# A change to a kernel

A Trainium2 kernel in raw Bass. Each change is traced through the code before it is run; then its result is given, and at the end why.

## The inputs

From the reference program:

~~~python
D_MODEL = 1024
BATCH = 1
SEQ = 512
DEPTH = 2
DEC_BATCH = 8
DEC_SEQ = 4
PAST_LEN = 256
PAGE_SIZE = 128
HEAD_DIM = 64
N_HEADS_A = 6
N_KV_A = 2
N_HEADS_B = 6
N_IDX_HEADS = 4
IDX_DIM = 64
TOPK_MAX = 256
POOL_WINDOWS = (2, 4, 8, 16)
N_POOL_GROUPS = 4
POOL_GROUP_DIM = 64
POOL_STATE = 15
WIDTH_A = N_HEADS_A * HEAD_DIM
WIDTH_KV_A = N_KV_A * HEAD_DIM
WIDTH_B = N_HEADS_B * HEAD_DIM
WIDTH_C = N_POOL_GROUPS * POOL_GROUP_DIM
MIX_WIDTH = WIDTH_A + WIDTH_B + WIDTH_C
IN_SPLITS = (WIDTH_A, WIDTH_KV_A, WIDTH_KV_A, N_IDX_HEADS * IDX_DIM, IDX_DIM, N_IDX_HEADS, WIDTH_B, WIDTH_B, WIDTH_B, WIDTH_C)
IN_WIDTH = sum(IN_SPLITS)
D_FF = 2816
CONV_WIDTH = 3
PLE_DIM = 256
ROPE_THETA = 10000.0
Q_BLOCK = 128
EPS = 1e-6
kernel_name = 'hybrid_dsa_stickbreak_pool_decoder_step'
~~~

The reference program's inputs, by name, type and shape:

~~~text
x_prompt: float32 [1, 512, 1024]
x_sample: float32 [8, 4, 1024]
cache_a_k: float32 [2, 20, 128, 2, 64]
cache_a_v: float32 [2, 20, 128, 2, 64]
cache_idx_k: float32 [2, 20, 128, 64]
cache_b_k: float32 [2, 20, 128, 6, 64]
cache_b_v: float32 [2, 20, 128, 6, 64]
state_pool: float32 [2, 8, 15, 256]
state_conv: float32 [2, 8, 2, 2816]
page_table: int32 [8, 2]
p_prompt: float32 [2, 1, 512, 256]
p_sample: float32 [2, 8, 4, 256]
g_attn: float32 [2, 1024]
w_in: float32 [2, 1024, 2372]
g_q_a: float32 [2, 64]
g_k_a: float32 [2, 64]
w_pool: float32 [2, 4, 64, 64]
pool_scale: float32 [2, 256]
w_out: float32 [2, 1024, 1024]
g_ffn: float32 [2, 1024]
w_up: float32 [2, 1024, 5632]
conv_w: float32 [2, 3, 2816]
conv_b: float32 [2, 2816]
w_down: float32 [2, 2816, 1024]
g_ple: float32 [2, 1024]
w_ple_gate: float32 [2, 1024, 1024]
w_ple_proj: float32 [2, 256, 1024]
~~~

## The kernel

This version passes the check below. Parts that the changes do not touch are left out, as marked.

~~~python
from contextlib import ExitStack
import concourse.bass as bass
import numpy as np
from concourse import mybir
F32 = mybir.dt.float32
F32R = mybir.dt.float32r
BF16 = mybir.dt.bfloat16
I32 = mybir.dt.int32
ALU = mybir.AluOpType
ACT = mybir.ActivationFunctionType
AX = mybir.AxisListType
P = 128
D = 1024
KD = D // P
LAYERS = 2
TP = 512
NB = 8
NS = 4
TS = NB * NS
T = TP + TS
# ... lines 21 to 25 left out
HD = 64
DFF = 2816
KF = DFF // P
PLE = 256
# ... lines 30 to 36 stand in the diff
UNITS = 106
RAW, SPLIT = 4, 2
DOWN_K = [8, 8, 6]
# ... lines 40 to 44 left out
NEG = -1.0e30
KEYS_S = PAST + TS
ROUNDS = TOPK_P // 8
# ... lines 48 to 54 stand in the diff
NM = M_NEW + 2 * TS
V_ATTN, V_FFN, V_PLE, V_CW, V_CB, V_PS = 0, 8, 16, 24, 90, 112
# ... lines 57 to 63 stand in the diff
    a[:, C_ID:C_ID + P] = p == c
    a[:, C_NTRI:C_NTRI + P] = -(p >= c).astype(np.float32)
    a[:, C_NONE:C_NONE + P] = -1.0
    a[:, C_ONE:C_ONE + P] = 1.0 / D
    for m in range(2):
        for half in range(2):
            w = 2 ** (2 * m + half + 1)
            r = slice(64 * half, 64 * half + 64)
# ... lines 72 to 80 left out
    for t in range(TILES):
# ... lines 82 to 98 left out
class Steps:
    def __init__(self, layer, per_layer):
        self.n, self.base = 0, layer * per_layer
    def step(self):
        self.n += 1
        return 1
    def value(self, n=None):
        return self.base + (self.n if n is None else n)
def build(nc, t_in, t_out):
    ctx = ExitStack()
    with ctx:
# ... lines 110 to 130 left out
        V = sb("V", [P, TILES, 512], F32, att)
# ... lines 132 to 149 left out
        x_tok = sb("x_tok", [P, TILES, 512], F32, stage)
        r_tok = sb("r_tok", [P, TILES, 512], F32, stage)
        t1 = sb("t1", [P, 512], F32, stage)
        t2 = sb("t2", [P, 512], F32, stage)
        gains = sb("gains", [P, 2, HD], F32, stage)
        hstat = sb("hstat", [P, TILES, 8], F32, stage)
# ... lines 156 to 250 left out
        def sg(name, per=1):
            s = ctx.enter_context(nc.semaphore(name))
            per_layer[s.name] = per
            return s
        con_ld, page_ld, con_cast = sg("con_ld"), sg("page_ld"), sg("con_cast")
        x_ld = [sg(f"x_ld{t}") for t in range(TILES)]
# ... lines 257 to 263 left out
        n_zero, n_sq, n_add, n_ss, n_rec = sg("n_zero", 3), sg("n_sq", 24), sg("n_add", 21), sg("n_ss", 3), sg("n_rec", 3)
        a_hi, a_lo = sg("a_hi", 24), sg("a_lo", 24)
        p_mm, p_ev = sg("p_mm", 12), sg("p_ev", 15)
# ... lines 267 to 273 stand in the diff
        u_ev = sg("u_ev", 2)
        u_tr, ph_ev, u_zero = sg("u_tr", 2), sg("ph_ev", 1), sg("u_zero", 1)
        u_cp = sg("u_cp", 1)
# ... lines 277 to 280 left out
        i_mm, i_relu, i_sc, i_diag, sel_ok = sg("i_mm", 12), sg("i_relu", 12), sg("i_sc", 12), sg("i_diag", 3), sg("sel_ok", 3)
# ... lines 282 to 301 left out
        dve_step, act_step, pool_step = sg("dve_step", 0), sg("act_step", 0), sg("pool_step", 0)
# ... lines 303 to 307 left out
        def hold(eng):
            eng.sem_inc(held, 1)
        DOWN_BANK = [0, 4, 6, 4]
        SUM_BANK = [6, 6, 2]
        PP_BANK, PROJ_BANK = [2, 3, 1], [0, 4, 6]
        KEEP_BANK = [6, 7, 6, 7, 6, 7]
        def prob_of(u, n):
            return prob[:, 2 * (u % 3) + n, :] if u % 3 < 2 else prob_c[:, n, :]
        SOFT_BANK = [0, 6]
# ... lines 317 to 323 stand in the diff
            return ap2.rearrange("p (h n) -> p h n", h=2)
        def psh(b):
            return ps[:, b:b + 2, 0:HALF]
# ... lines 327 to 341 left out
        def unit_cols(u):
            u = u % UNITS
            if u < U_F:
                a, b = CHUNK[u // 4]
# ... lines 346 to 392 left out
        def _(sp):
# ... lines 394 to 399 left out
            for l in range(LAYERS):
                L = bass.ds(l, 1)
# ... lines 402 to 406 left out
            for l in range(LAYERS):
                L = bass.ds(l, 1)
                def at(s, n):
                    return l * per_layer[s.name] + n
                def load_unit(u, i=0, per_turn=0):
                    sp.wait_ge(w_lo, at(w_lo, u + i * per_turn + 1))
                    hold(sp)
                    L = bass.ds(l + u // UNITS, 1)
# ... lines 415 to 418 left out
                    if u < U_F:
                        a, b = CHUNK[u // 4]
                        src = [(raw[:, :].rearrange("p (k n) -> p k n", k=2)[:, :, 0:b - a],
                                t_in["w_in"][L, 2 * P * (u % 4):2 * P * (u % 4 + 1), a:b].rearrange("o (k p) n -> p (o k) n", p=P))]
                    elif u < U_OUT:
                        c = F_COL[u - U_F]
                        src = [(k8, t_in["w_in"][L, :, c:c + P].rearrange("o (k p) n -> p (o k) n", p=P))]
                    elif u < U_UP:
                        m = u - U_OUT
                        w = t_in["w_out"][L, :, m * P:m * P + P]
                        src = [(k8[HD * n:HD * n + HD, 0:3, :],
                                w[:, 3 * HD * n:3 * HD * (n + 1), :].rearrange("o (j p) n -> p (o j) n", p=HD)) for n in range(2)]
                        src.append((k8[:, 3:8, :], w[:, 3 * P:, :].rearrange("o (k p) n -> p (o k) n", p=P)))
                    elif u < U_DOWN:
                        f2, val = (u - U_UP) // 2, (u - U_UP) % 2
                        cols = bass.ds(i * (P * per_turn // 2) + (f2 * P + val * DFF), P)
                        src = [(k8, t_in["w_up"][L, :, cols].rearrange("o (k p) n -> p (o k) n", p=P))]
                    elif u < U_PROJ:
# ... lines 437 to 439 left out
                        src = [(k8[:, 0:nk, :], t_in["w_down"][L, D * part_:D * part_ + nk * P, cols].rearrange("o (k p) n -> p (o k) n", p=P))]
                    elif u < U_GATE:
                        q = u - U_PROJ
                        src = [(raw[:, :].rearrange("p (k n) -> p k n", k=2),
                                t_in["w_ple_proj"][L, :, 512 * q:512 * q + 512].rearrange("o (k p) n -> p (o k) n", p=P))]
                    else:
                        cols = slice(P * (u - U_GATE), P * (u - U_GATE) + P)
                        src = [(k8, t_in["w_ple_gate"][L, :, cols].rearrange("o (k p) n -> p (o k) n", p=P))]
# ... lines 448 to 541 left out
                sp.wait_ge(kv_out, at(kv_out, 10 * 16))
# ... lines 543 to 549 left out
            sp.wait_ge(y_out, 16 * TILES)
        @block.gpsimd
        def _(pool):
            for l in range(LAYERS):
                L = bass.ds(l, 1)
                steps = Steps(l, POOL_STEPS)
                def at(s, n):
                    return l * per_layer[s.name] + n
                def store(name, t, inner, src, landed):
                    if t < 4:
                        to = t_out[name + "_p"][L, 0, P * t:P * t + P].rearrange(f"o p {inner} -> (o p) {'(n d)' if inner == 'n d' else 'd'}")
                    else:
                        to = t_out[name + "_s"][L].rearrange(f"o b s {inner} -> (o b s) {'(n d)' if inner == 'n d' else 'd'}")
                    pool.dma_start(to, src[0:TOKW[t]]).then_inc(landed, 16)
# ... lines 564 to 567 left out
                def add_square(i, k):
# ... lines 569 to 574 left out
                    pool.tensor_tensor(of, of, a_tmp[:, k % 2, :], ALU.add).then_inc(n_add, 1)
# ... lines 576 to 586 left out
                pool.tensor_scalar(gains[:, 0, :], gains[:, 0, :], 0.125, None, ALU.mult).then_inc(pool_step, steps.step())
                pool.wait_ge(pool_step, steps.value())
                hold(pool)
                for g, out in ((0, rot_q), (1, rot_k)):
                    gn = gains[:, g, :].unsqueeze(1)
                    cs, sn = (dcon[:, d:d + TILES * HD].rearrange("p (t d) -> p t d", d=HD) for d in (D_COS, D_SIN))
                    pool.tensor_tensor(out[:, 0, :, :], cs, gn.to_broadcast([P, TILES, HD]), ALU.mult)
# ... lines 594 to 627 stand in the diff
                    if m:
                        pool.wait_ge(pooled_ok, at(pooled_ok, m))
# ... lines 630 to 637 left out
                    src = (up, us)
                    for s in range(2 * m + 2):
# ... lines 640 to 642 left out
                        rows = slice(HD, P) if keep_low else slice(0, P)
                        pool.tensor_tensor(dst[0][rows, 2 * sh - 1:], src[0][rows, 2 * sh - 1:], src[0][rows, sh - 1:UN - sh], ALU.add)
                        pool.tensor_tensor(dst[1][rows, :, 2 * sh - 1:], src[1][rows, :, 2 * sh - 1:], src[1][rows, :, sh - 1:19 - sh], ALU.add).then_inc(pool_step, steps.step())
                        pool.wait_ge(pool_step, steps.value())
                        hold(pool)
                        low, src = src, dst
                    for rows, s2 in ((slice(0, HD), low), (slice(HD, P), src)):
# ... lines 650 to 653 left out
                        pool.tensor_tensor(first16[rows, :], s2[0][rows, 15:31],
                                           con[rows, C_INV16 + 16 * m:C_INV16 + 16 * m + 16], ALU.mult).then_inc(pool_step, steps.step())
                        pool.wait_ge(pool_step, steps.value())
# ... lines 657 to 659 left out
                        ins = pool.tensor_tensor(pooled[rows, m, 0:16], first16[rows, :], up[rows, 15:31], ALU.subtract)
                    ins.then_inc(pooled_ok, 1)
# ... lines 662 to 675 left out
                pool.memset(qam[:], 0.0).then_inc(pool_step, steps.step())
                pool.wait_ge(pool_step, steps.value())
                hold(pool)
                for i in range(2):
                    rows = slice(HD * i, HD * i + HD)
                    for j in range(3):
# ... lines 682 to 684 left out
                        ins = pool.tensor_copy(qam[rows, :, r:r + NS], featT[rows, F_QA + j, TP:T].rearrange("p (b s) -> p b s", s=NS))
                ins.then_inc(d_qp, 1)
# ... lines 687 to 737 left out
        def _(act):
            for l in range(LAYERS):
                steps = Steps(l, ACT_STEPS)
                def at(s, n):
                    return l * per_layer[s.name] + n
                def copy(out, in_, scale=1.0):
                    return act.activation(out, in_, ACT.Copy, scale=scale)
                def split(u, i=0, per_turn=0):
                    n = u + i * per_turn
                    slot = raw_slot(l, u)
                    act.wait_ge(w_ld[slot], (per_turn // RAW * 16) * i + ld_value(l, u))
                    act.wait_ge(w_used, at(w_used, n + 1))
                    cols = unit_cols(u)
                    for a, b in cols:
                        ins = copy(w_H[u % SPLIT][:, a:b], w_raw[slot][:, a:b])
                    ins.then_inc(w_hi, 1)
                def norm_block(i, k):
                    act.wait_ge(h_new, at(h_new, 8 * i + k + 1))
                    copy(normed(i)[0][:, k, :], hT[:, k, :], gain(i, l, k)).then_inc(a_hi, 1)
                    if k >= 2:
                        act.wait_ge(n_add, at(n_add, 7 * i + k - 1))
                    act.activation(a_tmp[:, k % 2, :], hT[:, k, :], ACT.Square).then_inc(n_sq, 1)
                def inverse(out, mean_sq, scale=1.0):
                    act.activation(out, mean_sq, ACT.Ln, bias=eps, scale=scale).then_inc(act_step, steps.step())
                    act.wait_ge(act_step, steps.value())
                    return act.activation(out, out, ACT.Exp, scale=-0.5)
                def root(i):
# ... lines 765 to 768 left out
                    for out, mean_sq, e in rows:
                        ins = act.activation(out, mean_sq, ACT.Ln, bias=e)
                    ins.then_inc(act_step, steps.step())
                    act.wait_ge(act_step, steps.value())
                    for out, mean_sq, e in rows:
                        ins = act.activation(out, out, ACT.Exp, scale=-0.5)
                    ins.then_inc(n_rec, 1)
                if l == 0:
                    act.wait_ge(vec_tr, 1)
                    for q in range(LAYERS):
                        ins = copy(vecT[q][:, :], ps[:, 2 + q, 0:NV])
                    ins.then_inc(vec_ev, 1)
# ... lines 781 to 785 left out
                def relu(t, e0, e1):
                    for e in range(e0, e1):
                        n = 4 * (t - 1) + e
                        act.wait_ge(i_mm, at(i_mm, n + 1))
                        if n >= 2:
                            act.wait_ge(i_sc, at(i_sc, n - 1))
                        act.activation(relu_s[:, n % 2, 0:P * (t + 1)], ps[:, I_BANK[e % 2], 0:P * (t + 1)], ACT.Relu,
                                       scale=0.125).then_inc(i_relu, 1)
                def turned(c, t):
                    g, n = 5 * c + t, TOKW[t]
                    f0, nb = CH_BLOCKS[c]
                    act.wait_ge(t_mm, at(t_mm, g + 1))
                    copy(featT[:, f0:f0 + nb, P * t:P * t + n],
                         ps[:, 7, 0:nb * P].rearrange("p (b q) -> p b q", q=P)[:, :, 0:n]).then_inc(t_ev, 1)
                def leave(c, t):
                    n = TOKW[t]
                    if t < 4:
                        act.wait_ge(p_mm, at(p_mm, 4 * c + t + 1))
                    else:
                        act.wait_ge(w_used, at(w_used, 4 * c + 3 + SPLIT + 1))
                    src, r = ps[0:n, (5 * c + t) % 7, :], r_col[0:n, t:t + 1]
# ... lines 807 to 817 stand in the diff
                def part_copy(c):
                    w = CHUNK[c][1] - CHUNK[c][0]
                    act.wait_ge(q_dec, at(q_dec, 2 * c + 2))
                    copy(q_part[:, 0:w], ps[:, (5 * c + 4) % 7, 0:w]).then_inc(q_cp, 1)
                split(2)
                split(3)
# ... lines 824 to 870 stand in the diff
                    return steps.n
                def stick_ln(h, raised):
                    act.wait_ge(act_step, steps.value(raised))
# ... lines 874 to 879 left out
                def out_copy(q):
                    act.wait_ge(b_o, at(b_o, 2 * q + 2))
                    copy(o_raw[:, q, :], ps[:, 5, :]).then_inc(b_cp, 1)
                def keys_back(t):
                    act.wait_ge(bk_tr, at(bk_tr, t + 1))
                    copy(kb_tok[0:TOKW[t], t, :], ps[0:TOKW[t], 6 + t % 2, 0:384]).then_inc(bk_ev, 1)
                for q in range(3):
# ... lines 887 to 891 left out
                    split(U_F + 2 * q + 5)
                    if q == 0:
                        act.wait_ge(ak_out, at(ak_out, 5 * 16))
                        act.wait_ge(ix_out, at(ix_out, 5 * 16))
# ... lines 896 to 900 left out
                    else:
                        for p in range(2):
                            copy(aH[:, 3 + p, 0:TP], o_raw[:, p, :]).then_inc(b_hi, 1)
# ... lines 904 to 909 left out
                copy(aH[:, 5, 0:TP], ps[:, 5, :]).then_inc(b_hi, 1)
                keys_back(3)
                keys_back(4)
                def a_exp(u):
                    t, s = u // 3, u % 2
                    W = P * (t + 1)
# ... lines 916 to 922 left out
                def a_turned(u):
                    t, j = u // 3, u % 3
                    for n in range(2):
# ... lines 926 to 929 left out
                        copy(probT[:, 0:t + 1, n, j, :], ps[:, TURN_BANK[m % 3], 0:P * (t + 1)].rearrange("p (b q) -> p b q", q=P)).then_inc(pt_ev, 1)
                def a_hi_out(t):
                    act.wait_ge(o_mm, at(o_mm, t + 1))
                    copy(aH[:, 0:3, P * t:P * t + P], ps[:, 4, 0:384].rearrange("p (j q) -> p j q", q=P)).then_inc(o_hi, 1)
# ... lines 934 to 988 left out
                def ffn(slot, f, k, uo, i=0, per_turn=0):
# ... lines 990 to 992 left out
                    act.activation(Cv[:, slot, :], G[:, slot, 0:GW - 2], ACT.Identity, bias=vec_at(l, V_CB, f),
                                   scale=vec_at(l, V_CW, f)).then_inc(c_1, 1)
# ... lines 995 to 1004 left out
                def p_split():
                    act.wait_ge(pp_tr, at(pp_tr, 1))
                    for b in range(3):
                        nt = 2 if b < 2 else 1
                        src = ps[:, PP_BANK[b], 0:nt * 256].rearrange("p (t k q) -> p k t q", k=2, q=P)
                        if b < 2:
                            ins = copy(pH[:, :, 256 * b:256 * b + 256].rearrange("p k (t q) -> p k t q", q=P), src)
                        else:
                            ins = copy(pH[:, :, TP:T], ps[:, PP_BANK[b], 0:256].rearrange("p (k q) -> p k q", q=P)[:, :, 0:TS])
# ... lines 1014 to 1020 left out
                for q in range(2):
                    for mm in range(4):
# ... lines 1023 to 1027 left out
                        copy(halves(projT[:, m, :]), psh(PROJ_BANK[m % 3])).then_inc(pr_ev, 1)
# ... lines 1029 to 1042 left out
        def _(dve):
# ... lines 1044 to 1048 left out
            for t in range(TILES):
                for b in range(2):
                    i, n = 2 * t + b, TOKW[t]
                    dve.wait_ge(rows_tr, i + 1)
                    ins = dve.tensor_copy(hT[:, 4 * b:4 * b + 4, P * t:P * t + n],
                                          ps[:, i % 8, :].rearrange("p (k q) -> p k q", q=P)[:, :, 0:n])
                    ins.then_inc((rows_ev if i < 2 else h_new), 1)
# ... lines 1056 to 1060 left out
            for l in range(LAYERS):
                steps = Steps(l, DVE_STEPS)
                def at(s, n):
                    return l * per_layer[s.name] + n
                def split(u, i=0, per_turn=0):
                    dve.wait_ge(w_hi, at(w_hi, u + i * per_turn + 1))
                    for a, b in unit_cols(u):
                        ins = dve.tensor_tensor(w_L[u % SPLIT][:, a:b], w_raw[raw_slot(l, u)][:, a:b],
                                                w_H[u % SPLIT][:, a:b].bitcast(F32), ALU.subtract)
                    ins.then_inc(w_lo, 1)
                def lo(out, full, hi):
                    return dve.tensor_tensor(out, full, hi.bitcast(F32), ALU.subtract)
                def norm_low(i, k):
                    hi, low = normed(i)
                    dve.wait_ge(a_hi, at(a_hi, 8 * i + k + 1))
                    dve.scalar_tensor_tensor(low[:, k, :], hT[:, k, :], gain(i, l, k), hi[:, k, :].bitcast(F32),
                                             ALU.mult, ALU.subtract).then_inc(a_lo, 1)
                def decode_rows(l_):
                    dve.wait_ge(h_new, 24 * l_ + KD)
                    dve.tensor_tensor(xq[:, :, :], hT[:, :, TP:T],
                                      vecT[l_][:, V_ATTN:V_ATTN + KD].unsqueeze(2).to_broadcast([P, KD, TS]), ALU.mult)
# ... lines 1082 to 1087 left out
                    decode_rows(0)
                    norm_low(0, KD - 1)
                dve.memset(hstat[:, :, :], 1.0).then_inc(hs_one, 1)
# ... lines 1091 to 1110 stand in the diff
                    else:
                        groups = [(0, heads, *(dcon[0:n, d + 64 * t:d + 64 * t + 64] for d in (D_COS, D_SIN)))]
                    a = t1[0:n, 0:w].rearrange("p (h d) -> p h d", d=HD)
                    b = t2[0:n, 0:w].rearrange("p (h d) -> p h d", d=HD)
                    for h0, h1, cs, sn in groups:
                        m = h1 - h0
                        cs, sn = cs.unsqueeze(1), sn.unsqueeze(1)
                        dve.tensor_tensor(a[:, h0:h1, :], x[:, h0:h1, :], cs.to_broadcast([n, m, HD]), ALU.mult)
                        dve.tensor_tensor(b[:, h0:h1, 0:32], x[:, h0:h1, 32:64], sn[:, :, 0:32].to_broadcast([n, m, 32]), ALU.mult)
                        ins = dve.tensor_tensor(b[:, h0:h1, 32:64], x[:, h0:h1, 0:32], sn[:, :, 32:64].to_broadcast([n, m, 32]), ALU.mult)
                    ins.then_inc(dve_step, steps.step())
                    dve.wait_ge(dve_step, steps.value())
                    for out, a0, a1, order in parts:
                        i0, i1 = t1[0:n, a0:a1], t2[0:n, a0:a1]
                        if order:
                            i0, i1 = (v.rearrange("p (n j d) -> p n j d", n=2, j=3) for v in (i0, i1))
                            out = out.rearrange("p (j n d) -> p n j d", n=2, j=3)
                        ins = dve.tensor_tensor(out, i0, i1, ALU.add)
                    ins.then_inc(rope_ok, 1)
# ... lines 1130 to 1140 stand in the diff
                    W = P * (t + 1)
                    sc = score_of(t)
                    for e in range(e0, e1):
                        n = 4 * (t - 1) + e
                        dve.wait_ge(i_relu, at(i_relu, n + 1))
                        if e == 0:
                            ins = dve.tensor_scalar(sc, relu_s[:, n % 2, 0:W], wi[:, t, 0:1], None, ALU.mult)
                        else:
                            dve.wait_ge(i_sc, at(i_sc, n))
                            ins = dve.scalar_tensor_tensor(sc, relu_s[:, n % 2, 0:W], wi[:, t, e:e + 1], sc, ALU.mult, ALU.add)
                        ins.then_inc(i_sc, 1)
                def select(t, r0, r1):
                    sc = score_of(t)
                    if r0 == r1:
                        return
                    if r0 == 0:
                        dve.wait_ge(i_diag, at(i_diag, t))
                    hold(dve)
                    for _ in range(r0, r1):
                        dve.max(m8[:, :], sc).then_inc(dve_step, steps.step())
                        dve.wait_ge(dve_step, steps.value())
                        hold(dve)
                        dve.match_replace(sc, m8[:, :], sc, TAKEN).then_inc(dve_step, steps.step())
                        dve.wait_ge(dve_step, steps.value())
                        hold(dve)
                    if r1 == ROUNDS:
                        dve.tensor_scalar(bias_of(t), sc, CUT, NEG, ALU.is_gt, ALU.mult).then_inc(sel_ok, 1)
                def feature_out(n):
                    dve.wait_ge(w_used, at(w_used, U_F + n + SPLIT + 1))
                    b = F_BANK[n]
                    if n < 6:
                        blk = (F_QB if n % 2 == 0 else F_KB) + n // 2
                        dve.scalar_tensor_tensor(halves(featT[:, blk, :]), psh(b), 0.125 if n % 2 == 0 else 1.0,
                                                 halves(r_all[:, :]), ALU.mult, ALU.mult).then_inc(f_ev, 1)
# ... lines 1175 to 1178 left out
                    dve.tensor_tensor(u_p[:, m, 15:15 + HALF], ps[:, b, 0:HALF], r_all[:, 0:HALF], ALU.mult)
                    dve.tensor_tensor(u_p[:, m, 15 + HALF:15 + TP], ps[:, b + 1, 0:TP - HALF], r_all[:, HALF:TP], ALU.mult)
                    dve.tensor_tensor(u_s[:, m, :, 15:19], ps[:, b + 1, TP - HALF:HALF].rearrange("p (b s) -> p b s", s=NS),
                                      r_all[:, TP:T].rearrange("p (b s) -> p b s", s=NS), ALU.mult).then_inc(u_ev, 1)
                split(2)
# ... lines 1184 to 1227 stand in the diff
                    dve.wait_ge(b_ln, at(b_ln, h + 1))
                    dve.scalar_tensor_tensor(Lb[:, h % 2, :], Lb[:, h % 2, :], 44.0, bz_all(h), ALU.min, ALU.max).then_inc(b_max, 1)
# ... lines 1230 to 1250 stand in the diff
                select(3, 4, 7)
                stick_max(4)
                stick_max(5)
# ... lines 1254 to 1257 left out
                for m in range(2):
                    ins = dve.tensor_copy(u_c[:, m, :].rearrange("p (b r) -> p b r", r=15), u_s[:, m, :, NS:])
                ins.then_inc(u_cp, 1)
# ... lines 1261 to 1263 left out
                select(3, 7, 13)
                def row_max(u):
# ... lines 1266 to 1269 left out
                    dve.tensor_reduce(stat[:, s, 1, :], ps[:, SOFT_BANK[s]:SOFT_BANK[s] + 2, 0:P * (t + 1)], AX.X, ALU.max, negate=True).then_inc(q_max, 1)
                def a_norm(u):
# ... lines 1272 to 1275 left out
                    dve.reciprocal(stat[:, s, 3, :], stat[:, s, 2, :]).then_inc(dve_step, steps.step())
                    dve.wait_ge(dve_step, steps.value())
                    for n in range(2):
                        pr = prob_of(u, n)[:, 0:P * (t + 1)]
                        dve.tensor_scalar(pr, pr, stat[:, s, 3, n:n + 1], None, ALU.mult).then_inc(q_norm, 1)
# ... lines 1281 to 1394 left out
                def p_low():
                    for b in range(3):
                        dve.wait_ge(pp_hi, at(pp_hi, b + 1))
                        if b < 2:
                            q = slice(256 * b, 256 * b + 256)
                            for k in range(2):
                                ins = lo(pL[:, k, q].rearrange("p (t q) -> p t q", q=P),
                                         ps[:, PP_BANK[b], :].rearrange("p (t k q) -> p k t q", k=2, q=P)[:, k],
                                         pH[:, k, q].rearrange("p (t q) -> p t q", q=P))
                        else:
                            ins = lo(pL[:, :, TP:T], ps[:, PP_BANK[b], 0:256].rearrange("p (k q) -> p k q", q=P)[:, :, 0:TS], pH[:, :, TP:T])
# ... lines 1406 to 1445 left out
        def _(pe):
# ... lines 1447 to 1458 left out
            for l in range(LAYERS):
                def at(s, n):
                    return l * per_layer[s.name] + n
# ... lines 1462 to 1476 left out
                def square_sum(i):
                    of, last = squares(i), a_tmp[:, 1, :]
                    for n, x in enumerate((of[:, :], last)):
# ... lines 1480 to 1486 left out
                        if i == 0:
                            for t in range(TILES):
                                mm = pe.matmul(ps[0:TOKW[t], 5, t:t + 1], x[:, P * t:P * t + TOKW[t]], mean[:, 0:1],
# ... lines 1490 to 1498 left out
                def turn(c, t):
                    g, n = 5 * c + t, TOKW[t]
                    pe.wait_ge(rope_ok, at(rope_ok, g + 1))
                    if g >= 1:
                        pe.wait_ge(t_ev, at(t_ev, g))
                    else:
                        pe.wait_ge(ph_ev, at(ph_ev, 1))
                    hold(pe)
                    for b in range(CH_BLOCKS[c][1]):
                        mm = pe.transpose(ps[:, 7, P * b:P * b + n], r_tok[0:n, t, P * b:P * b + P], ident[0:n, 0:n])
                    mm.then_inc(t_mm, 1)
                def index(t, e):
# ... lines 1511 to 1519 stand in the diff
                        rows = slice(HD * i, HD * i + HD)
                        pe.matmul(ps[:, I_BANK[i], 0:P * (t + 1)], featT[rows, F_QI + e // 2, P * t:P * t + P], featT[rows, F_KI, 0:P * (t + 1)],
                                  start=True, stop=True).then_inc(i_mm, 1)
                def decode_step(c, step):
                    i, w = 5 * c + 4, CHUNK[c][1] - CHUNK[c][0]
                    if c == 0:
                        pe.wait_ge(a_lo, at(a_lo, KD))
                    elif step == 0:
                        pe.wait_ge(p_ev, at(p_ev, i - 6))
                    if step:
                        u = 4 * c + 3
                        pe.wait_ge(w_ld[raw_slot(l, u)], ld_value(l, u))
                    for j in range(4):
                        k = 4 * step + j
                        raw = w_raw[raw_slot(l, 4 * c + k // 2)]
                        mm = pe.matmul(ps[TS * j:TS * j + TS, i % 7, 0:w], xq[:, k, :], raw[:, 512 * (k % 2):512 * (k % 2) + w],
                                       start=step == 0, stop=True, skip_group_check=True)
                    mm.then_inc(q_dec, 1)
                for c in range(3):
                    w = CHUNK[c][1] - CHUNK[c][0]
                    for k in range(KD):
# ... lines 1541 to 1545 left out
                        wh, wl = (x[u % SPLIT][:, 512 * (k % 2):512 * (k % 2) + w] for x in (w_H, w_L))
                        for t in range(TILES - 1):
                            i, n = 5 * c + t, TOKW[t]
# ... lines 1549 to 1554 stand in the diff
                                    pe.wait_ge(gt_r, at(gt_r, -1 if i == 0 else 0))
                            tok = slice(P * t, P * t + n)
# ... lines 1557 to 1562 stand in the diff
                        if k == KD - 1:
                            pe.wait_ge(q_cp, at(q_cp, c + 1))
                            mm = pe.matmul(ps[0:TS, (5 * c + 4) % 7, 0:w], con[:, C_SUM:C_SUM + TS], q_part[:, 0:w], start=True, stop=True)
                        if k % 2:
# ... lines 1567 to 1584 stand in the diff
                    x = slice(HALF * half, HALF * half + HALF)
                    if k0 == 0 and half == 0:
                        pe.wait_ge(w_lo, at(w_lo, RAW + u + 1))
                    if k0 == 0:
                        if n == 0:
                            pe.wait_ge(p_ev, at(p_ev, 9 + half))
                        elif n == 1:
                            pe.wait_ge(p_ev, at(p_ev, 11 + half))
                        elif n == 2:
                            pe.wait_ge(p_ev, at(p_ev, 13 + half))
                        elif n < 7:
                            pe.wait_ge(f_ev, at(f_ev, n))
# ... lines 1597 to 1618 stand in the diff
                        pe.wait_ge(p_ev, at(p_ev, 15))
                        pe.wait_ge(i_relu, at(i_relu, 12))
# ... lines 1621 to 1623 left out
                    for i in range(4):
                        for n in range(2):
                            rows = slice(HD * n, HD * n + HD)
# ... lines 1627 to 1678 left out
                def a_logits(u):
                    t, j, s = u // 3, u % 3, u % 2
                    W = P * (t + 1)
# ... lines 1682 to 1809 left out
                heads = own[:, :, 0:24]
# ... lines 1811 to 1978 left out
def kernel(**inputs):
# ... lines 1980 to 1985 left out
    for name, a in given.items():
        arrays[f"in_{name}"] = a
        t_in[name] = nc.dram_tensor(f"in_{name}", a.shape, mybir.dt.from_np(a.dtype), kind="ExternalInput").ap()
# ... lines 1989 to 1993 left out
~~~

## The check

Each version is built for the chip and then run in the instruction-level simulator with its race detector on. The run must end, and the outputs must be finite and agree with the reference within bounds. A version can fail by a data race, a semaphore race, a deadlock, NaN or inf, wrong values, a read of memory that it has not written, or a refusal by the build. The simulator fills memory that was never written with NaN and refuses most reads of bytes that still belong to an earlier tile.

## Change 1, to the kernel above

~~~diff
--- before.py
+++ after.py
@@ -30,7 +30,7 @@
 EPS = 1e-6
 TOKW = [P, P, P, P, TS]
 TILES = len(TOKW)
-CHUNK = [(0, 512), (512, 964), (1732, 2116)]
+CHUNK = [(512, 964), (0, 512), (1732, 2116)]
 F_COL = [964, 1348, 1092, 1476, 1220, 1604, 2116, 2244]
 UNIT = 1024
 U_IN, U_F, U_OUT, U_UP, U_DOWN, U_PROJ, U_GATE = 0, 12, 20, 28, 72, 96, 98
@@ -48,7 +48,7 @@
 SOFT = 6
 C_ID, C_NTRI, C_NONE, C_ONE, C_INVW, C_INV16, C_EPS, C_1, C_SUM = 0, 128, 256, 384, 512, 514, 546, 547, 548
 NC = 580
-ACT_STEPS, DVE_STEPS, POOL_STEPS = 12, 157, 12
+ACT_STEPS, DVE_STEPS, POOL_STEPS = 12, 148, 12
 D_COS, D_SIN, D_MA = 0, 320, 640
 ND = 928
 M_REP, M_NEW = 2 * P, 4 * P
@@ -57,7 +57,7 @@
 NV = 114
 F_QA, F_KA, F_QI, F_KI, F_QB, F_KB = 0, 3, 4, 6, 7, 10
 SC_OFF = [0, 0, 256, 640]
-CH_BLOCKS = [(F_QA, 4), (F_QI, 3)]
+CH_BLOCKS = [(F_QI, 3), (F_QA, 4)]
 def shape_constants():
     p, c = np.arange(P)[:, None], np.arange(P)[None, :]
     a = np.zeros((P, NC), np.float32)
@@ -267,7 +267,7 @@
         q_dec, q_cp = sg("q_dec", 6), sg("q_cp", 3)
         qk_ok, rope_ok = sg("qk_ok", 5), sg("rope_ok", 10)
         hs_one = sg("hs_one", 1)
-        hs_ss, hs_rec = sg("hs_ss", 1), sg("hs_rec", 1)
+        hs_ss, hs_rec = sg("hs_ss", 5), sg("hs_rec", 1)
         t_mm, t_ev = sg("t_mm", 10), sg("t_ev", 10)
         f_ev, bk_tr, bk_ev = sg("f_ev", 6), sg("bk_tr", 5), sg("bk_ev", 5)
         ak_out, ix_out, bk_out, kv_out = sg("ak_out", 80), sg("ix_out", 80), sg("bk_out", 80), sg("kv_out", 160)
@@ -317,7 +317,7 @@
         TURN_BANK = [2, 3, 5]
         PAGE_BANK = [5, 7, 4]
         F_BANK = [1, 3, 5, 6, 6, 6, 6, 6]
-        I_BANK = [7, 0]
+        I_BANK = [3, 4]
         def act_at(of, f):
             return of[:, bass.ds(f, 1), :].rearrange("p o n -> p (o n)")
         def halves(ap2):
@@ -594,34 +594,33 @@
                     for a in (0, 32):
                         pool.tensor_tensor(out[:, 1, :, a:a + 32], sn[:, :, a:a + 32],
                                            gn[:, :, 32 - a:64 - a].to_broadcast([P, TILES, 32]), ALU.mult)
-                pool.wait_ge(hs_rec, at(hs_rec, 1))
-                hold(pool)
                 for t in range(TILES):
-                    n = TOKW[t]
                     pool.wait_ge(p_ev, at(p_ev, t + 1))
-                    x = x_tok[0:n, t, :].rearrange("p (h d) -> p h d", d=HD)
-                    pool.tensor_tensor(x, x, hstat[0:n, t, :].unsqueeze(2).to_broadcast([n, 8, HD]), ALU.mult).then_inc(qk_ok, 1)
-                for t in range(TILES):
+                    hold(pool)
+                    store("a_v", t, "n d", V[:, t, 0:128], kv_out)
                     pool.wait_ge(rope_ok, at(rope_ok, t + 1))
                     hold(pool)
-                    store("a_k", t, "n d", r_tok[:, t, 384:512], ak_out)
-                for t in range(TILES):
-                    pool.wait_ge(p_ev, at(p_ev, 5 + t + 1))
-                    hold(pool)
-                    store("a_v", t, "n d", V[:, t, 0:128], kv_out)
-                    pool.wait_ge(rope_ok, at(rope_ok, 5 + t + 1))
-                    hold(pool)
                     store("idx_k", t, "d", r_tok[:, t, 256:320], ix_out)
-                for t in range(TILES):
-                    pool.wait_ge(p_ev, at(p_ev, 10 + t + 1))
-                    hold(pool)
-                    store("b_v", t, "n d", V[:, t, 128:512], kv_out)
                 for t in range(1, 4):
                     pool.wait_ge(i_sc, at(i_sc, 4 * t))
                     hold(pool)
                     blk = score_of(t)[:, P * t:P * t + P]
                     pool.affine_select(out=blk, in_=blk, compare_op=ALU.is_ge, fill=MASKED, base=0,
                                        pattern=[[-1, P]], channel_multiplier=1).then_inc(i_diag, 1)
+                pool.wait_ge(hs_rec, at(hs_rec, 1))
+                hold(pool)
+                for t in range(TILES):
+                    n = TOKW[t]
+                    pool.wait_ge(p_ev, at(p_ev, 5 + t + 1))
+                    x = x_tok[0:n, t, :].rearrange("p (h d) -> p h d", d=HD)
+                    pool.tensor_tensor(x, x, hstat[0:n, t, :].unsqueeze(2).to_broadcast([n, 8, HD]), ALU.mult).then_inc(qk_ok, 1)
+                for t in range(TILES):
+                    pool.wait_ge(rope_ok, at(rope_ok, 5 + t + 1))
+                    hold(pool)
+                    store("a_k", t, "n d", r_tok[:, t, 384:512], ak_out)
+                    pool.wait_ge(p_ev, at(p_ev, 10 + t + 1))
+                    hold(pool)
+                    store("b_v", t, "n d", V[:, t, 128:512], kv_out)
                 pool.memset(qim, 0.0).then_inc(d_zero, 1)
                 def pool_means(m):
                     UN = 15 + TP
@@ -807,11 +806,14 @@
                     if c == 0:
                         if t == 0:
                             act.wait_ge(n_rec, at(n_rec, 1))
-                        ins = copy(x_tok[0:n, t, :], src, r)
+                        copy(V[0:n, t, 0:128], src[:, 0:128], r)
+                        ins = copy(x_tok[0:n, t, 0:324], src[:, 128:452], r)
                     elif c == 1:
-                        copy(V[0:n, t, 0:128], src[:, 0:128], r)
-                        act.wait_ge(rope_ok, at(rope_ok, t + 1))
-                        ins = copy(x_tok[0:n, t, 0:324], src[:, 128:452], r)
+                        act.wait_ge(rope_ok, at(rope_ok, 5 if t == 0 else t + 1))
+                        if t >= 2:
+                            act.wait_ge(hs_ss, at(hs_ss, t - 1))
+                        copy(x_tok[0:n, t, :], src, r)
+                        ins = act.activation((t1, t2)[t % 2][0:n, :], src, ACT.Square, scale=r)
                     else:
                         ins = copy(V[0:n, t, 128:512], src[:, 0:384], r)
                     ins.then_inc(p_ev, 1)
@@ -824,47 +826,51 @@
                 root(0)
                 split(4)
                 part_copy(0)
-                for t in range(TILES):
+                leave(0, 0)
+                split(5)
+                for t in range(1, TILES):
                     leave(0, t)
-                split(5)
-                split(6)
-                act.wait_ge(hs_ss, at(hs_ss, 1))
-                inverse(hstat[:, :, :], hstat[:, :, :]).then_inc(hs_rec, 1)
                 act.wait_ge(u_tr, at(u_tr, 1))
                 for m in range(2):
                     ins = copy(u_s[:, m, :, 0:15], ps[:, 7, 128 * m:128 * m + 120].rearrange("p (b r) -> p b r", r=15))
                 ins.then_inc(ph_ev, 1)
+                split(6)
+                turned(0, 0)
+                turned(0, 1)
+                turned(0, 2)
                 split(7)
+                turned(0, 3)
+                turned(0, 4)
+                relu(1, 0, 4)
                 split(8)
                 part_copy(1)
-                turned(0, 0)
+                relu(2, 0, 4)
+                relu(3, 0, 4)
                 leave(1, 0)
                 leave(1, 1)
                 split(9)
-                turned(0, 1)
                 leave(1, 2)
-                turned(0, 2)
                 leave(1, 3)
+                leave(1, 4)
                 split(10)
-                turned(0, 3)
-                leave(1, 4)
-                turned(0, 4)
+                act.wait_ge(hs_ss, at(hs_ss, 5))
+                inverse(hstat[:, :, :], hstat[:, :, :], 1.0 / HD).then_inc(hs_rec, 1)
                 split(11)
-                turned(1, 0)
                 part_copy(2)
                 split(12)
-                turned(1, 1)
-                turned(1, 2)
-                turned(1, 3)
-                turned(1, 4)
-                for t in range(2):
-                    leave(2, t)
+                leave(2, 0)
+                leave(2, 1)
                 split(13)
                 for t in range(2, TILES):
                     leave(2, t)
-                for t in range(1, 4):
-                    relu(t, 0, 4)
-                    split(U_F + t + 1)
+                turned(1, 0)
+                turned(1, 1)
+                split(14)
+                turned(1, 2)
+                turned(1, 3)
+                split(15)
+                turned(1, 4)
+                split(16)
                 def stick_exp(h):
                     act.wait_ge(b_z, at(b_z, h + 1))
                     act.activation(Lb[:, h % 2, :], bz_all(h), ACT.Exp).then_inc(act_step, steps.step())
@@ -1091,20 +1097,13 @@
                 dve.wait_ge(lay_ld, at(lay_ld, 6 * 16))
                 def head_squares(t):
                     n = TOKW[t]
-                    dve.wait_ge(p_ev, at(p_ev, t + 1))
-                    dve.scalar_tensor_tensor(t1[0:n, :], x_tok[0:n, t, :], 1.0 / HD, x_tok[0:n, t, :], ALU.mult, ALU.mult).then_inc(dve_step, steps.step())
-                    dve.wait_ge(dve_step, steps.value())
-                    total = dve.tensor_reduce(hstat[0:n, t, :], t1[0:n, :].rearrange("p (h d) -> p h d", d=HD), AX.X, ALU.add)
-                    if t < TILES - 1:
-                        total.then_inc(dve_step, steps.step())
-                        dve.wait_ge(dve_step, steps.value())
-                    else:
-                        total.then_inc(hs_ss, 1)
+                    dve.wait_ge(p_ev, at(p_ev, 5 + t + 1))
+                    dve.tensor_reduce(hstat[0:n, t, :], (t1, t2)[t % 2][0:n, :].rearrange("p (h d) -> p h d", d=HD), AX.X, ALU.add).then_inc(hs_ss, 1)
                 def rotate(t, heads, parts):
                     n = TOKW[t]
                     w = heads * HD
-                    if (heads, t) != (8, 0):
-                        dve.wait_ge(rope_ok, at(rope_ok, t if heads == 8 else 5 + t))
+                    if (heads, t) != (5, 0):
+                        dve.wait_ge(rope_ok, at(rope_ok, t if heads == 5 else 5 + t))
                     x = x_tok[0:n, t, 0:w].rearrange("p (h d) -> p h d", d=HD)
                     if heads == 8:
                         groups = [(0, 6, rot_q[0:n, 0, t, :], rot_q[0:n, 1, t, :]), (6, 8, rot_k[0:n, 0, t, :], rot_k[0:n, 1, t, :])]
@@ -1130,11 +1129,13 @@
                 def qk(t):
                     n = TOKW[t]
                     dve.wait_ge(qk_ok, at(qk_ok, t + 1))
+                    dve.wait_ge(t_mm, at(t_mm, t + 1))
+                    dve.wait_ge(ix_out, at(ix_out, 5 * 16))
+                    hold(dve)
                     rotate(t, 8, [(r_tok[0:n, t, 0:384], 0, 384, True), (r_tok[0:n, t, 384:512], 384, 512, False)])
                 def index(t):
                     n = TOKW[t]
-                    dve.wait_ge(p_ev, at(p_ev, 5 + t + 1))
-                    dve.wait_ge(t_mm, at(t_mm, t + 1))
+                    dve.wait_ge(p_ev, at(p_ev, t + 1))
                     dve.tensor_scalar(wi[0:n, t, :], x_tok[0:n, t, 320:324], 0.5, None, ALU.mult)
                     rotate(t, 5, [(r_tok[0:n, t, 0:320], 0, 320, False), (r_tok[0:n, t, 320:384], 256, 320, False)])
                 def weigh(t, e0, e1):
@@ -1184,44 +1185,46 @@
                 split(3)
                 split(4)
                 dve.wait_ge(hs_one, at(hs_one, 1))
+                index(0)
+                split(5)
+                index(1)
+                index(2)
+                split(6)
+                index(3)
+                index(4)
+                split(7)
+                weigh(1, 0, 2)
+                weigh(1, 2, 4)
+                select(1, 0, 2)
+                split(8)
+                weigh(2, 0, 2)
+                weigh(2, 2, 4)
+                select(1, 2, 3)
+                weigh(3, 0, 2)
+                weigh(3, 2, 4)
+                select(1, 3, 4)
                 head_squares(0)
+                split(9)
                 head_squares(1)
                 head_squares(2)
-                split(5)
                 head_squares(3)
                 head_squares(4)
-                split(6)
-                split(7)
+                split(10)
+                select(1, 4, 7)
+                split(11)
                 qk(0)
                 qk(1)
-                split(8)
+                split(12)
                 qk(2)
-                split(9)
                 qk(3)
+                split(13)
                 qk(4)
-                index(0)
-                split(10)
-                index(1)
-                split(11)
-                index(2)
-                index(3)
-                split(12)
-                index(4)
-                split(13)
-                weigh(1, 0, 2)
                 feature_out(0)
-                weigh(1, 2, 4)
                 split(14)
-                select(1, 0, 2)
-                weigh(2, 0, 2)
-                select(1, 2, 3)
-                weigh(2, 2, 4)
+                select(1, 7, 9)
                 feature_out(1)
                 split(15)
-                select(1, 3, 5)
-                weigh(3, 0, 2)
-                select(1, 5, 6)
-                weigh(3, 2, 4)
+                select(1, 9, 13)
                 feature_out(2)
                 split(16)
                 def stick_max(h):
@@ -1230,21 +1233,21 @@
                 def stick_lo(q):
                     dve.wait_ge(b_hi, at(b_hi, q + 1))
                     lo(aL[:, 3 + q, 0:TP], ps[:, 6, :], aH[:, 3 + q, 0:TP]).then_inc(b_lo, 1)
-                select(1, 6, 11)
+                select(1, 13, 16)
+                select(2, 0, 2)
                 stick_max(0)
                 stick_max(1)
                 feature_out(3)
                 split(17)
-                select(1, 11, 16)
-                select(2, 0, 7)
+                select(2, 2, 9)
                 feature_out(4)
                 split(18)
-                select(2, 7, 10)
+                select(2, 9, 13)
                 stick_max(2)
                 stick_max(3)
                 feature_out(5)
                 split(19)
-                select(2, 10, 16)
+                select(2, 13, 16)
                 select(3, 0, 4)
                 feature_out(6)
                 split(20)
@@ -1511,9 +1514,9 @@
                     n = 4 * (t - 1) + e
                     for i in range(2):
                         if n + i == 0:
-                            pe.wait_ge(t_ev, at(t_ev, 10))
+                            pe.wait_ge(t_ev, at(t_ev, 4))
                         elif n + i == 1:
-                            pe.wait_ge(p_ev, at(p_ev, 15))
+                            pe.wait_ge(p_ev, at(p_ev, 5))
                         else:
                             pe.wait_ge(i_relu, at(i_relu, n + i - 1))
                     for i in range(2):
@@ -1549,6 +1552,8 @@
                             if k == 0:
                                 if i >= 7:
                                     pe.wait_ge(p_ev, at(p_ev, i - 6))
+                                    if i in (10, 11):
+                                        pe.wait_ge(i_relu, at(i_relu, i + 1))
                                 elif i == 5:
                                     pe.wait_ge(n_rec, at(n_rec, 1))
                                 elif i in (0, 2) and l:
@@ -1557,6 +1562,11 @@
                             mm = tri_product(ps[0:n, i % 7, 0:w], aH[:, k, tok], aL[:, k, tok], wh, wl, k == 0, k == KD - 1)
                             if k == KD - 1:
                                 mm.then_inc(p_mm, 1)
+                            if c == 1 and t == 1:
+                                if k in (2, 4):
+                                    turn(0, 1 if k == 2 else 4)
+                                elif k > 4:
+                                    index(k - 4, 2)
                         if k == 5:
                             decode_step(c, 0)
                             decode_step(c, 1)
@@ -1567,18 +1577,18 @@
                             mm.then_inc(w_used, 1)
                         if c == 0 and k == 4:
                             square_sum(0)
-                        if c == 1 and k == 1:
+                        if c == 1 and k == 0:
                             pe.wait_ge(lay_ld, at(lay_ld, 6 * 16))
                             pe.wait_ge(n_rec, at(n_rec, 1))
                             hold(pe)
                             for m in range(2):
                                 mm = pe.transpose(ps[:, 7, P * m:P * m + 120], pst_tok[0:120, P * m:P * m + P], ident[0:120, 0:120])
                             mm.then_inc(u_tr, 1)
-                        if c == 1 and k == 7:
-                            turn(0, 0)
-                        if c == 2:
-                            turn(*((0, k + 1) if k < 4 else (1, k - 4)))
-                turn(1, 4)
+                        if c == 1 and k in (1, 2, 3):
+                            turn(0, (0, 2, 3)[k - 1])
+                        if c == 1 and k in (4, 5, 6):
+                            index(k - 3, 0)
+                turn(1, 0)
                 def feature(n, half, k0=0, k1=KD):
                     u = U_F + n
                     H, Lo = w_H[u % SPLIT], w_L[u % SPLIT]
@@ -1597,22 +1607,17 @@
                         else:
                             pe.wait_ge(u_ev, at(u_ev, 1))
                         if n == 3 and half:
-                            pe.wait_ge(i_relu, at(i_relu, 12))
+                            pe.wait_ge(t_ev, at(t_ev, 10))
                     for k in range(k0, k1):
                         wk = slice(P * k, P * k + P)
                         mm = tri_product(ps[:, F_BANK[n] + half, 0:HALF], H[:, wk], Lo[:, wk], aH[:, k, x], aL[:, k, x], k == 0, k == KD - 1)
                     if half and k1 == KD:
                         mm.then_inc(w_used, 1)
-                for t in range(1, 4):
+                for n in range(3):
                     for half in range(2):
-                        feature(t - 1, half, 0, 4)
-                        if t > 1:
-                            index(t, 2 * half)
-                        elif half:
-                            index(1, 0)
-                        feature(t - 1, half, 4, KD)
-                    if t == 1:
-                        index(1, 2)
+                        feature(n, half)
+                        if 2 * n + half < 4:
+                            turn(1, 2 * n + half + 1)
                 def logits(q):
                     pe.wait_ge(f_ev, at(f_ev, 2 * q + 2 if q else 3))
                     if q == 0:
~~~

### Trace

1. The hunks in order:
   - CHUNK swaps its first two ranges. DVE_STEPS goes from 157 to 148. CH_BLOCKS is swapped. hs_ss becomes 5 per layer. I_BANK becomes [3, 4].
   - Pool: the a_v and idx_k stores come first, then the diagonal masks, then the head scaling and the a_k and b_v stores.
   - ACT: `leave` writes V and x_tok[0:324] for c=0. For c=1 it writes x_tok and a Square into t1/t2. The issue order changes.
   - DVE: `head_squares`, `rotate`, `qk`, `index` and the order change.
   - PE: index waits, guards for i=10 and 11, placement of turns and index products, and feature guards change.

2. Chunk widths. c=0 is now 452 wide: V takes 128 columns and x_tok takes `src[:, 128:452]`, 324 columns. The head weights stay at 320:324. Loads and `unit_cols` take widths from CHUNK. `part_copy(1)` now reads 512 columns of bank 9%7=2 on all partitions, while c=0 t=2 filled only 452. Can columns 452:512 be unwritten NaN? The first transposes fill bank i%8 for i=0..7, and the DVE copy reads each whole [P, 512] bank, all with n=128, so bank 2 was written in full. Closed.

3. Step counts. The old `head_squares` spent 5+4=9 DVE steps per layer, and 157-9=148. select(1) still covers 0-2-3-4-7-9-13-16; select(2) covers 0-2-9-13-16. `inverse` still spends one ACT step. The counts agree.

4. t1 and t2, now written by ACT. For t=0, `act.wait_ge(rope_ok, at(rope_ok, 5 ...))` ends every index rotation's reads of t1, t2 and x_tok. t=1 takes t2 behind that wait. t=2 reuses t1 behind hs_ss 1, t=3 takes t2 behind hs_ss 2, t=4 takes t1 behind hs_ss 3, the reduce of t=2. DVE's reduce waits p_ev 6+t, incremented by the Square itself. qk(0) overwrites t1 after qk_ok, which follows hs_rec and hs_ss 5. Ordered throughout.

5. Arithmetic. Square(r·x) summed, then Ln with scale 1/64 plus eps, equals the old mean square. The memset of 1.0 keeps unused rows of tile 4 finite. The Trainium skill gives ACTIVATE as func(scale·in+bias), with per-partition pointer scales and PSUM operands, so the Square is legal.

6. r_tok. index(t) writes 0:384, turn(0,t) reads three blocks, and idx_k is stored from 256:320. qk(t) writes 0:512 after t_mm t+1 and ix_out 80. Does t_mm count tiles in order? At c=1: k=1 ends with turn(0,0); k=2 has turn(0,1) inside and turn(0,2) at its end; k=3 turn(0,3); k=4 turn(0,4) inside. The order is 0,1,2,3,4, so the wait is exact.

7. PSUM. c=1 accumulates in banks 5, 6, 0, 1 with decode in 2; turns use bank 7. Index uses 3 and 4, last held by i=3 and i=4. Its first pair waits t_ev 4 and p_ev 5, so both are drained and key tiles 0..3 are in featT. c=2 takes bank 3 at i=10 and bank 4 at i=11, behind i_relu 11 and 12, the last even n=10 and odd n=11. The Trainium skill says `first_mm` clears only the written bank, so products between the c=1 accumulations leave those sums alone. feature(3) half 1 enters bank 7 behind t_ev 10, the new last reader there.

8. Deadlock, c=1 start. Unit 4 serves k=0,1; DVE splits it before index(0). k=0 waits p_ev 1 and 2 for banks 0 and 1; ACT's split(5) between those leaves needs unit 3 used, already true. u_tr comes at the end of k=0; ph_ev then precedes split(6), which needs unit 4 used at k=1. k=2 needs split(5) on DVE, behind index(0) only. turn(0,1) needs rope_ok 2 and t_ev 1, from index(1) and turned(0,0). turn(0,4) at k=4 needs t_ev 4, which follows ACT split(7), whose w_used comes at k=3 before turn(0,3). No cycle.

9. Middle. index(1,0) ends k=4; index(1,2) inside k=5 needs i_relu 1 and 2, which ACT gives before split(8). Its n=2 relu needs i_sc 1, from weigh(1,0,2) after split(7). select(1,0,2) needs i_diag 1; Pool reaches it after p_ev 5 and rope_ok 5 only. ACT split(8) needs unit 6 used at the end of k=5, before index(2,0). part_copy(1) needs q_dec 4, issued in that same k=5. index(2,2) at k=6 needs i_relu 6, behind part_copy(1) and weighing on n=4. index(3,2) at k=7 needs i_relu 10, with i_sc coming from weigh(2,*). All supplied earlier.

10. Late part. leave(1,2) waits hs_ss 1, which DVE issues before split(9); leave(1,3) and leave(1,4) need hs_ss 2 and 3, with p_ev 7 and 8 before them. ACT split(10) needs unit 8 used; i=12 and 13 need only p_ev 6 and 7. hs_rec follows hs_ss 5, then Pool scales and qk(0) runs after DVE split(11), so c=2 can finish. turn(1,0) needs rope_ok 6. turn(1,1) needs t_ev 6, from turned(1,0) after leave(2,4), which needs only unit 11 used. turn(1,3) needs t_ev 8, behind ACT split(14), satisfied by feature(0). feature(2) needs DVE split(14) after feature_out(0). The chain ends cleanly.

11. Second layer: V columns 0:128 are now overwritten at leave(0,0), earlier than before. Can the old a_v store still be reading? SP waits kv_out 160 near the layer's end, and ACT's split(4), before leave(0,0), waits for a unit whose load appears to follow it; the load calls themselves are left out. r_tok's old stores are covered by ACT's ak_out and ix_out waits at q==0.

12. Remaining: relu_s and the scores now live beside x_tok. Whether they share bytes is decided by lines left out; printed lines show no overlap. logits(0)'s i_relu 12 wait still holds.

13. No printed line leaves an access unordered or a wait unmet. The riskiest new access is ACT's Square into t1/t2, closed by rope_ok 5 and `hs_ss, t - 1`; second is index in banks 3 and 4, closed by the i=10, 11 guards. A pass is forecast, with residual doubt over hidden buffer placement.

Verdict before the run: it passes the check (chance of passing: 80 in 100).

### Result

The version passed the check. It also gave the right result on a Trainium2 chip.

## Why change 1 passed

A near version failed with a semaphore race:

~~~text
SemaphoreRace: DVE (I-5227) waits for semaphore $145 ix_out >= 16, which can be met by Pool (I-2627) (incremented it to 16) and also by Pool (I-2651) (incremented it to 80): on hardware the wait may pass after either.
~~~

From that version to this one:

~~~diff
--- before.py
+++ after.py
@@ -1131,5 +1131,5 @@
                     dve.wait_ge(qk_ok, at(qk_ok, t + 1))
                     dve.wait_ge(t_mm, at(t_mm, t + 1))
-                    dve.wait_ge(ix_out, at(ix_out, 16 * (t + 1)))
+                    dve.wait_ge(ix_out, at(ix_out, 5 * 16))
                     hold(dve)
                     rotate(t, 8, [(r_tok[0:n, t, 0:384], 0, 384, True), (r_tok[0:n, t, 384:512], 384, 512, False)])
~~~

The riskiest place is `r_tok`. Index rotation now comes first, and `store("idx_k", t, "d", r_tok[:, t, 256:320], ix_out)` reads columns that `qk(t)` later rewrites through `r_tok[0:n, t, 0:384]`. Before the change, `index(t)` followed `qk(t)` and wrote only 0:384, while the pending `a_k` store read 384:512, so no such wait was needed.

The line that keeps it right is `dve.wait_ge(ix_out, at(ix_out, 5 * 16))`. Pool issues five stores, each adding 16 to one semaphore, so 80 is reached only when all five have landed.

The near version differs in that one line: it waited for `16 * (t + 1)`. The message names the DVE wait for `ix_out >= 16`, which Pool's I-2627 (to 16) or I-2651 (to 80) can meet. A count of 16 therefore does not prove that tile 0's store has finished reading.

The rule comes from the message and from the Trainium skill's DMA page: nothing orders DMAs across engines, an intermediate count does not tell which bytes landed, and two in flight on one semaphore can fill each other's count. What the near version does on a chip: not run.

The trace in hindsight. The forecast was right. Step 6 decided it, citing "ix_out 80", but it argued only the `t_mm` order and never said why a partial count would fail.

Step 2 closes on the old transposes; `decode_step(1)` itself writes all 512 columns on 4 × 32 = 128 partitions.

Step 9, "after p_ev 5 and rope_ok 5 only": false. The mask also waits `at(i_sc, 4 * t)`, 4 for t=1, which `weigh(1, 2, 4)` supplies before `select(1, 0, 2)`. Step 9, "weighing on n=4": false. i_relu 6 is the n=5 relu, which waits i_sc 4, so n=0 to 3.

Steps 11 and 12 rested on left-out lines; the pass settles their doubts for the simulator, and the correct chip result is consistent with it.

To carry over. When reordering makes a compute write overwrite the source of several DMA stores sharing one semaphore, check that the wait asks for the total of all stores in flight, save those whose increments are ordered after the wait or after the increments it counts, not a per-store share.
